# A change to a kernel

A Trainium2 kernel in raw Bass. Each change is traced through the code before it is run; then its result is given, and at the end why.

## The inputs

From the reference program:

~~~python
D_MODEL = 1024
BATCH = 1
SEQ = 256
DEPTH = 2
MLA_HEADS = 8
MLA_NOPE = 64
MLA_ROPE = 32
MLA_V = 64
MLA_QK = MLA_NOPE + MLA_ROPE
MLA_Q_RANK = 256
MLA_KV_RANK = 128
ROPE_THETA = 10000.0
Q_BLOCK = 128
MOBA_HEADS = 8
MOBA_HEAD_DIM = 64
MOBA_W = MOBA_HEADS * MOBA_HEAD_DIM
MOBA_BLOCK = 256
MOBA_TOPK = 3
MOBA_Q_CHUNK = 16
S5_GROUP = 16
S5_GROUPS = D_MODEL // S5_GROUP
S5_STATE = 64
S5_CHUNK = 128
DT_MIN = 1e-3
DT_MAX = 1e-1
D_FF = 4 * D_MODEL
EPS = 1e-6
N_EVEN = (DEPTH + 1) // 2
N_ODD = DEPTH // 2
IN_SIZES = [MLA_Q_RANK, MLA_KV_RANK, MLA_ROPE, MOBA_W, MOBA_W, MOBA_W]
IN_COLS = sum(IN_SIZES)
IN_SPLITS = [int(v) for v in np.cumsum(IN_SIZES)[:-1]]
MIX_WIDTH = MLA_HEADS * MLA_V + MOBA_W
DEPTH_2 = 1
D_MIX = D_MODEL
CONV_CH = D_MIX // 2
CONV_GROUPS = 8
CONV_K = 3
N_HEADS = 8
N_KV_HEADS = 2
HEAD_DIM = 64
ATTN_WIDTH = N_HEADS * HEAD_DIM
KV_WIDTH = N_KV_HEADS * HEAD_DIM
IN_WIDTH = 3 * CONV_CH + ATTN_WIDTH + 2 * KV_WIDTH
WINDOW = 128
BLOCK = 128
def setup_inputs(seed=0):
    out = dict(first_inputs(seed))
    for name, value in second_inputs(seed + 1).items():
        if name != "x":
            out[name + "_2"] = value
    return out
def setup_inputs(seed=0):
    import zlib
    import numpy as np
    out = dict(_drawn_inputs(seed))
    spreads = {}
    factors = {'mix_norm_g': 5.642,
     'g_cq': 8.0,
     'g_ckv': 8.0,
     'g_qn_mla': 8.0,
     'g_kn_mla': 8.0,
     'g_qn_moba': 8.0,
     'g_kn_moba': 8.0,
     'lam_re': 64.0,
     'lam_im': 30.368,
     'log_dt': 34.544,
     'b_re': 40.392,
     'b_im': 41.152,
     'c_re': 42.0,
     'c_im': 40.736,
     'b_ada_2': 3.953,
     'norm1_g_2': 2.674,
     'q_norm_g_2': 8.0,
     'k_norm_g_2': 8.0,
     'sinks_2': 200.0,
     'rel_bias_2': 11.591,
     'conv_out_g_2': 102.439,
     'attn_out_g_2': 100.492,
     'norm2_g_2': 30.16,
     'ffn_norm_g': 4.872,
     'peer_wq_2': 3.788,
     'peer_keys_2': 3.868,
     'peer_u_2': 4.853,
     'peer_v_2': 3.876}
    for name, (base, spread) in spreads.items():
        noise = np.random.default_rng([zlib.crc32(name.encode()), seed]).standard_normal(out[name].shape)
        drawn = base * np.exp(spread * noise) if base else spread * noise
        out[name] = jnp.asarray(drawn.astype(out[name].dtype))
    for name, factor in factors.items():
        out[name] = (out[name] * factor).astype(out[name].dtype)
    return out
~~~

## The kernel

This version passes the check below. Parts that the changes do not touch are left out, as marked.

~~~python
import math
from contextlib import ExitStack
import concourse.bass as bass
from concourse import mybir
import numpy as np
ALU = mybir.AluOpType
ACT = mybir.ActivationFunctionType
AX = mybir.AxisListType
F32 = mybir.dt.float32
F32R = mybir.dt.float32r
U32 = mybir.dt.uint32
I32 = mybir.dt.int32
NEG = -1.0e30
EPS = 1e-6
UNIT = 1024
NRAW = 4
NDEEP = 8
CUT = 512
# ... lines 19 to 25 stand in the diff
OFF_GB = OFF_XR + 2048
OFF_HN = OFF_GB + 2048
OFF_SM = OFF_HN + 2048
def small_layout():
    cols = [("ident", 128), ("mixg", 16), ("lre", 32), ("lim", 32), ("ldt", 32), ("cmask", 128), ("iota", 128), ("bones", 128), ("ones", 1), ("eps", 1),
            ("cos", 32), ("sin", 32), ("iota16", 16), ("starts", 16), ("i32", 32),
# ... lines 32 to 35 left out
    at, out = 0, {}
# ... lines 37 to 40 left out
SML, SMN = small_layout()
# ... lines 42 to 47 left out
    at, out = 0, []
    for first, last, width in ((0, 1, 16), (1, 4, 8), (4, 8, 4), (8, 16, 1)):
# ... lines 50 to 56 left out
        self.sem, self.n, self.at = sem, 0, {}
# ... lines 58 to 66 left out
class Bank(Signal):
    def take(self, e, *use):
        if self.n:
            e.wait_ge(self.sem, self.n)
        self(*use)
# ... lines 72 to 80 left out
    for _ in main:
# ... lines 82 to 92 left out
    for _ in steps:
# ... lines 94 to 97 left out
def build_in(ctx, nc, T, out):
    ar = ctx.enter_context(nc.sbuf_tensor("arena", [128, WORDS], F32))
# ... lines 100 to 114 left out
    parts_in = sem("parts_in")
# ... lines 116 to 121 left out
    mm_done = signal("matmul_done")
    u_done = signal("up_units_done")
    bank = [signal(f"bank{i}_empty", Bank) for i in range(8)]
# ... lines 125 to 128 left out
    copied = signal("copied")
# ... lines 130 to 151 left out
    pick_v = signal("pick_vector")
# ... lines 153 to 159 left out
    def V(off, *dims, p0=0, p1=128):
        n = 1
        for d in dims:
            n *= d
        ap = ar[p0:p1, off:off + n]
        if len(dims) == 2:
            ap = ap.rearrange("p (a b) -> p a b", a=dims[0])
        elif len(dims) == 3:
            ap = ap.rearrange("p (a b c) -> p a b c", a=dims[0], b=dims[1])
        return ap
    def sm(name, p1=128):
        o, n = SML[name]
        return ar[0:p1, OFF_SM + o:OFF_SM + o + n]
    def B(ap, shape):
        return ap.to_broadcast(list(shape))
    def pb(i, *dims):
        n = 1
        for d in dims:
            n *= d
        ap = ps[i][:, 0:n]
        if len(dims) == 2:
            ap = ap.rearrange("p (a b) -> p a b", a=dims[0])
        elif len(dims) == 3:
            ap = ap.rearrange("p (a b c) -> p a b c", a=dims[0], b=dims[1])
        return ap
    places = {}
    def stat(name, n):
        if name not in places:
            places[name] = sum(m for _, m in places.values()), n
            assert sum(m for _, m in places.values()) <= NST - 32
        o = OFF_ST + places[name][0]
        return ar[:, o:o + n]
# ... lines 192 to 195 left out
    for layer in range(2):
        plan += [(f"ff1_{layer}", T["w_ff1"][layer, u], UNIT, 2) for u in range(32)]
        plan += [(f"ff2_{layer}", T["w_ff2"][layer, u], UNIT, 2) for u in range(32)]
        if layer == 0:
            plan += [("w_glu", T["w_glu"][u], UNIT, 2) for u in range(16)]
    plan += [("w_qkv", T["w_qkv0"][u], UNIT, 2) for u in range(4)]
    plan += [("w_qkv", T["w_qkv1"][u], 512, 2) for u in range(4)]
    plan += [("w_conv", T["w_conv"][u], UNIT, 2) for u in range(12)]
    plan += [("w_out", T["w_out"][u], UNIT, 2) for u in (0, 2, 3, 4, 6, 1, 7, 5)]
    plan += [("peer_wq", T["peer_wq"][u], UNIT, 2) for u in range(16)]
    plan += [("peer_u", T["peer_u"][u], UNIT, 0) for u in range(128)]
    plan += [("peer_v", T["peer_v"][u], UNIT, 2) for u in range(128)]
    chunks = [(i, c) for i, x in enumerate(plan) for c in range(x[3])]
    end = {}
    for n, (i, _) in enumerate(chunks):
        end[plan[i][0]] = n + 1
    last_cut = {i: n for n, (i, _) in enumerate(chunks)}
    len_of = {name: sum(plan[i][0] == name for i, _ in chunks) for name in end}
    first_u = next(i for i, x in enumerate(plan) if x[0] == "peer_u")
    first_v = next(i for i, x in enumerate(plan) if x[0] == "peer_v")
    DEEP = (23552, OFF_GB + 1024, OFF_HN, OFF_HN + 1024)
    def raw_place(i):
        m = i - first_v
        turn, k = divmod(m, NDEEP)
        if m < 0:
            return OFF_RING + (i % NRAW) * UNIT, ring_in[i % NRAW], i // NRAW + 1, i - NRAW
        if k < NDEEP - NRAW:
            return DEEP[k], deep_in[k], turn + 1, i - NDEEP if turn else None
        r = (first_v + k) % NRAW
# ... lines 225 to 230 left out
        _, landed, count, _ = raw_place(i)
# ... lines 232 to 237 left out
        i, _ = chunks[n]
# ... lines 239 to 242 left out
    ident = sm("ident")
# ... lines 244 to 316 left out
    def groups(gens):
        first, last = {0: 24, 4: 23, 6: 28, 2: 33}, {4: 29, 0: 28, 6: 32, 2: 37}
# ... lines 319 to 356 left out
    ADA_PARTS = (2, 5, 0, 1, 3, 4)
# ... lines 358 to 362 left out
    def ada_column(n):
        part, k = ADA_PARTS[n // 8], n % 8
# ... lines 365 to 382 left out
    i32, d_rows, g_rows = V(SK, 32), V(SK + 32, 32), V(SK + 64, 32)
# ... lines 384 to 394 left out
    ident4 = sm("ident").rearrange("p (c j) -> p j c", j=4)
# ... lines 396 to 401 left out
    def s5_bent(b):
        return V(OFF_HN + 512 * b, 8, 64)
    def s5_turns(b):
        n = OFF_GB - SROT
        o = SROT - 20480 + 512 * b
        return V(20480, 2, n)[:, :, o:o + 512]
    X = V(0, 128, ND)
# ... lines 409 to 429 stand in the diff
        return 1 + 250 * (n - N_LATE) // (N_PASS - N_LATE)
    qp = V(QP, 16, 256)
    scs = V(SCO, 2, 16, 128)
    keys = V(18432, 16, 128)
    def score_bank(t, b):
        return 2 + (2 * b + 1 - t) % 4
    SEL, SEL2 = 13312, 10240
# ... lines 437 to 441 left out
    PW, PJ = V(SEL2, 128), V(SEL2 + 128, 128)
    PM, PJf = V(SEL2 + 256, 128), V(SEL2 + 384, 128)
    STEP, PX, PY = V(OFF_HN + 1024, 8, 16), V(OFF_HN + 1152, 128), V(OFF_HN + 1280, 128)
    RIA = [V(SEL2 + 512 + 128 * m, 128) for m in range(3)]
    SUM = V(SEL2 + 896, 8)
    TMP = [V(OFF_HN + 256 * m, 256) for m in range(2)]
    PICK_ROWS, PICK_EXP, PICK_END = 12, {1: 18, 0: 53}, {1: 23, 0: 54}
    iaT, ibT, gT = V(OFF_GB, 256), V(OFF_GB + 256, 256), V(OFF_GB + 512, 256)
    nib, ng = V(OFF_GB + 768, 64, 2), V(OFF_GB + 896, 64, 2)
    iota = sm("iota")
    ONES_AT = (OFF_HN, OFF_HN + 1024, 23552)
    def one_hots(s):
        o = ONES_AT[s % len(ONES_AT)]
        return V(o, 4, 128), V(o + 512, 4, 128)
    def one_hot_by(s, k):
        if k == 0:
            return "vector"
        return "pool" if k == 1 or k == 2 and s % 2 else "scalar"
    def spread_steps():
        n_left, s, emptied, known, late, due, queue = 4 * (64 - N_EARLY // 2), 0, 0, N_EARLY // 2, None, [], []
        n_spread = ND // 4
        i, row = 0, N_BETWEEN
# ... lines 464 to 498 left out
    def sync_program(e):
        e.dma_start(V(OFF_SM, SM_FIRST), T["small"][:, 0:SM_FIRST]).then_inc(small_in, 16)
        e.wait_ge(x_in[0], 16)
        for i, (_, source, _, _) in enumerate(plan):
# ... lines 503 to 513 left out
            if i == 2:
                e.dma_start(V(OFF_SM + SM_FIRST, SMN - SM_FIRST), T["small"][:, SM_FIRST:SMN]).then_inc(rest_in, 16)
            elif i == 5:
                e.dma_start(V(RANK, 2, 768), T["w_uq"].rearrange("k p n -> p k n")).then_inc(rank_in, 16)
                e.dma_start(V(RANK + 1536, 1024), T["w_ukv"]).then_inc(rank_in, 16)
    def tensor_program(e):
        at = dict(n=0)
        def mm(o, l, r, start, stop):
            return e.matmul(o, l, r, start=start, stop=stop)
        def three(o, l, r, start, stop):
# ... lines 524 to 666 left out
        def heads_T(src, nh, d, rows, *key):
            for b in range((nh + 3) // 4):
                bk = head_bank(*key, b)
                if b == 0:
                    e.wait_ge(*scaled["heads", rows])
# ... lines 672 to 693 left out
        def attention(name, att, ready):
            def scores(u):
# ... lines 696 to 701 left out
                if c["bias"] is None:
                    if u == 0:
                        e.wait_ge(*copied["mask"])
# ... lines 705 to 956 left out
        def group_rms(c, at_row):
# ... lines 958 to 974 left out
            for n in range(4):
                for g in range(2):
                    ins = mm(pb(bk, 4, 128)[64 * g:64 * g + 64, n, :], B(wide[:, n, g:g + 1], [128, 64]), ident, True, True)
            ins.then_inc(*mm_done("group_wide", c))
            yield
        def scores(b):
# ... lines 981 to 983 left out
            for t in (1, 0):
                bk = score_bank(t, b)
                bank[bk].take(e, "key_scores", t, b)
                for m in range(4):
                    ins = mm(pb(bk, 4, 128)[:, m, :], qp[:, 4 * b + m, t * 128:(t + 1) * 128], keys[:, 4 * b + m, :],
                             True, True)
                ins.then_inc(*mm_done("key_scores", t, b))
        def pick():
            for t in (1, 0):
# ... lines 993 to 998 stand in the diff
                for m in range(3):
                    ins = e.transpose(pb(6, 4, 128)[:, m, :], RIA[m], ident)
                ins.then_inc(*turned("picked", t))
                if t == 1:
# ... lines 1003 to 1008 stand in the diff
            w = raw(first_u + u).rearrange("p (k n) -> p k n", k=8)
            e.wait_ge(*raw_in(first_u + u))
            src = hT5
            if u == 0:
                e.wait_ge(*bank[7]["norm", 5])
            elif u == U_COPY:
                e.wait_ge(*copied["u input"])
            if u >= U_COPY:
                src = hU
            if m == 0:
                bank[j % 2].take(e, "u", j)
            for k in range(8):
                ins = mm(pb(j % 2, 2, ND)[:, m, :], w[:, k, :], src[:, k, 0:ND], k == 0, k == 7)
# ... lines 1022 to 1025 left out
        def rows_of_h():
            e.wait_ge(*bank[7]["norm", 5])
            for n in range(4):
                bk, first, half = row_bank[n], 192 + 32 * (n // 2), n % 2
                bank[bk].take(e, "rows", n)
                for k in range(4):
                    for sg in range(4):
                        ins = mm(pb(bk, 4, 128)[32 * sg:32 * sg + 32, k, :], hT5[:, 4 * half + k, first:first + 32],
                                 ident, True, True)
                ins.then_inc(*mm_done("rows", n))
            e.wait_ge(*copied["part input"])
            for n in range(4, 6):
                bk = row_bank[n]
                bank[bk].take(e, "rows", n)
# ... lines 1040 to 1051 stand in the diff
        def down_T(name):
            for j in range(63):
                hi, both_parts = HQ[j % 4][0], HQB[:, j % 4]
                for m in range(2):
                    first = j == 0 and m == 0
                    if (j, m) in ROW_SUMS:
                        row_sums(*ROW_SUMS[j, m])
                    for hf in range(2):
# ... lines 1060 to 1062 left out
                        for b in ((0, 2, 3, 1) if first else range(4)):
                            k, cols = 4 * hf + b, slice(128 * b, 128 * b + 128)
                            if first:
                                bank[k].take(e, name)
                            mm(pb(k, 2, ND), h[:, cols], both_parts[:, m, :, 0:ND], first, False)
                            ins = mm(pb(k, 2, ND)[:, 0, :], l[:, cols], hi[:, m, 0:ND], False, False)
                        ins.then_inc(*w_used())
            down_T_last(name)
        def down_T_last(name):
# ... lines 1072 to 1078 left out
            for hf in range(2):
                for b in range(4):
                    k, cols = 4 * hf + b, slice(128 * b, 128 * b + 128)
                    for m in range(2):
                        h, l = piece(2 * m + hf)
# ... lines 1084 to 1090 stand in the diff
                for t in range(2):
                    bk = 4 * hf + t
                    for k in range(4 * hf, 4 * hf + 4):
                        e.wait_ge(*bank[k]["peer_v"])
                    bank[bk].take(e, "out", t, hf)
                    for kk in range(4):
                        ins = e.transpose(ps[bk][:, 128 * kk:128 * kk + 128],
                                          row_out[:, 4 * hf + kk, 128 * t:128 * t + 128], ident)
# ... lines 1099 to 1101 left out
        for _ in range(9):
            mm(pb(2, 4, 128)[:, 0, :], zeros, zeros, True, True)
# ... lines 1104 to 1128 left out
        for n, _ in enumerate(steps):
# ... lines 1130 to 1187 left out
    def vector_program(e):
        at = dict(n=0, cut=0, last=end["peer_wq"] - 1)
        def tt(o, a, b, op):
            return e.tensor_tensor(o, a, b, op)
        def ts(o, a, s1, s2, op0, op1=None):
            return e.tensor_scalar(o, a, s1, s2, op0, op1) if op1 is not None else e.tensor_scalar(o, a, s1, None, op0)
        def stt(o, a, s, b, op0, op1):
            return e.scalar_tensor_tensor(out=o, in0=a, scalar=s, in1=b, op0=op0, op1=op1)
# ... lines 1196 to 1222 left out
        def norm_scale(s, t):
# ... lines 1224 to 1227 left out
            ts(scale_at(s)[:, t, :], ident, ss, None, ALU.mult).then_inc(*diagonal("norm", s, t))
# ... lines 1229 to 1283 left out
        def rope_products(src, nh, name):
# ... lines 1285 to 1291 left out
            tt(m[3], x2, c, ALU.mult).then_inc(*roped(name, "products"))
        def rope_sums(src, nh, name):
            x1, x2, m = rope_parts(src, nh)
            e.wait_ge(*roped[name, "products"])
            tt(x1, m[0], m[1], ALU.subtract)
            tt(x2, m[2], m[3], ALU.add).then_inc(*roped(name))
        def heads_sum(n, d, sq_at, event):
            r = stat(f"heads {event}", n)
            e.wait_ge(*squared["heads", event])
            e.tensor_reduce(r, V(sq_at, n, d), AX.X, ALU.add).then_inc(*stats("heads_sum", event))
            e.wait_ge(*stats["heads_sum", event])
            ts(r, r, 1.0 / d, EPS, ALU.mult, ALU.add).then_inc(*stats("heads_var", event))
        def heads_scale(src, n, d, event):
# ... lines 1305 to 1308 left out
            tt(src, src, B(r.unsqueeze(2), [128, n, d]), ALU.mult).then_inc(*scaled("heads", event))
# ... lines 1310 to 1347 left out
        def attention(name, att):
            def mask(u):
# ... lines 1350 to 1353 left out
                if c["bias"] is None:
                    e.tensor_reduce(nm, sp, AX.X, ALU.max, negate=True).then_inc(*masked(name, u))
# ... lines 1356 to 1366 left out
            def norm(u):
# ... lines 1368 to 1370 left out
                else:
                    e.wait_ge(*exped[name, u])
                    tt(dn, dn, att.SE[:, u, :], ALU.add).then_inc(*shared(name, "sum", u))
                    e.wait_ge(*shared[name, "sum", u])
# ... lines 1375 to 1391 left out
        def add_to_x(bk, t, j, event, gate=None):
# ... lines 1393 to 1444 left out
        def ada_end():
            e.wait_ge(*ada_v["piece", N_ADA - 1])
            mod = modT.rearrange("p r k -> p (r k)")
            tt(mod, mod, sm("bada"), ALU.add).then_inc(*ada_v("mod"))
            tt(last_gate, last_gate, sm("bgate"), ALU.add).then_inc(*ada_v("last gate"))
# ... lines 1450 to 1464 left out
        def ffn(layer, side=iter(())):
# ... lines 1466 to 1485 left out
            e.memset(stat(f"norm{s + 1}", 5)[:, 2:3], EPS).then_inc(*stats("eps", s + 1))
# ... lines 1487 to 1506 left out
        def s5_tables():
# ... lines 1508 to 1545 left out
            for h in range(2):
                tt(skip[h], B(i32.unsqueeze(1), [128, 16, 32]),
                   B(d_rows[:, 16 * h:16 * h + 16].unsqueeze(2), [128, 16, 32]), ALU.mult).then_inc(*tab_v("skip", h))
# ... lines 1549 to 1553 left out
            e.tensor_copy(Ei[:, :, 1:2], trow(FI).unsqueeze(2)).then_inc(*tab_v("turn", 0))
# ... lines 1555 to 1583 left out
            for jj in range(4):
                rows = slice(32 * jj, 32 * jj + 32)
# ... lines 1586 to 1671 left out
        def conv_chunk(c):
# ... lines 1673 to 1677 left out
            stt(y[:, 1:256], cg[:, 0:255], cw[:, 1, c:c + 1], y[:, 1:256], ALU.mult, ALU.add).then_inc(*conv_v("tap1", c))
            e.wait_ge(*conv_v["tap1", c])
            stt(y[:, 2:256], cg[:, 0:254], cw[:, 0, c:c + 1], y[:, 2:256], ALU.mult, ALU.add).then_inc(*conv_v("tap0", c))
# ... lines 1681 to 1745 left out
        def pick(t):
            if t == 0:
                e.wait_ge(*pick_v["gates", 1])
# ... lines 1749 to 1781 left out
            stt(PX, PM, 40.0, PX, ALU.is_ge, ALU.add).then_inc(*pick_v("place sum", t))
            e.wait_ge(*pick_v["place sum", t])
# ... lines 1784 to 1791 left out
            for which, pf, row, op in ((0, PM, "starts", ALU.is_ge), (1, PJf, "iota16", ALU.is_equal)):
                if which == 1:
                    e.wait_ge(*pick_v["split_f", t])
                for q in range(2):
                    r, h4 = slice(64 * q, 64 * q + 64), slice(4 * q, 4 * q + 4)
                    tt(EQ[:, r, :], B(pf[:, r].unsqueeze(2), [128, 64, 16]),
                       B(sm(row).unsqueeze(1), [128, 64, 16]), op).then_inc(*pick_v("eq", t, which, q))
# ... lines 1799 to 1807 left out
                    if t == 0 and which == 0 and q == 0:
                        e.wait_ge(*mm_done["parts"])
                        e.wait_ge(*pick_v["rows"])
                    e.tensor_reduce(RIA[which][:, r], EQ[:, r, :], AX.X, ALU.add).then_inc(*pick_v("sum", t, which, q))
                    e.wait_ge(*pick_v["sum", t, which, q])
                    yield
            R3 = RIA[2].rearrange("p (h k) -> p h k", h=8)
            tt(R3, TV, B(TV[:, :, 0:1], [128, 8, 16]), ALU.subtract).then_inc(*pick_v("less_max", t))
            yield
            e.wait_ge(*exped["gates", t])
            e.tensor_reduce(SUM, R3, AX.X, ALU.add).then_inc(*pick_v("gate_sum", t))
# ... lines 1819 to 1821 left out
            tt(R3, R3, B(SUM.unsqueeze(2), [128, 8, 16]), ALU.mult).then_inc(*pick_v("gates", t))
# ... lines 1823 to 1827 left out
        def one_hot(s):
            oa, ob = one_hots(s)
            if s >= len(ONES_AT):
                e.wait_ge(*mm_done["spread", s - len(ONES_AT)])
# ... lines 1832 to 1846 left out
        def u_late(j, to):
            bk = j % 2
            w = V(OFF_SCR, 2, 256)[:, :, 0:to]
            xs = X[:, 2 * j:2 * j + 2, :]
            e.wait_ge(*bank[bk]["u", j])
            tt(xs[:, :, 0:to], xs[:, :, 0:to], w, ALU.mult).then_inc(*gated("u", j))
        def row_indices():
            for g in range(2):
                old, s = slice(64 + 32 * g, 96 + 32 * g), slice(32 * g, 32 * g + 32)
                for sg in range(4):
# ... lines 1857 to 1883 stand in the diff
                own = slice(ROW_FIRST[g], ROW_FIRST[g + 1])
                products = row_a[:, own]
                e.wait_ge(*bent["rows", g])
                tt(products, products, row_g[:, own], ALU.mult).then_inc(*rows_v("gated", g))
                e.wait_ge(*rows_v["gated", g])
            e.wait_ge(gather_in[n % 4], 16 * (n // 4 + 1))
            if kind == "u":
                ins = e.scalar_tensor_tensor(out=slot, in0=slot, scalar=1.0, in1=row_h[g], op0=ALU.mult,
                                             op1=ALU.mult, accum_out=a)
            elif p in ROW_FIRST:
                ins = ts(row_acc[g], slot, a, None, ALU.mult)
            else:
                e.wait_ge(*rows_v["pass", nth["v", p - 1]])
                ins = stt(row_acc[g], slot, a, row_acc[g], ALU.mult, ALU.add)
# ... lines 1898 to 1906 left out
        for ks, last in (((0,), 0), ((1,), 1), ((2, 3), 2), ((4, 5), 3)):
# ... lines 1908 to 1912 left out
        for k, _ in enumerate(lin_tok()):
            if k == 4:
                mean_square(0)
            elif k == 5:
                e.wait_ge(*got_rest)
                for n, d in (("gqmla", 96), ("gqmoba", 64), ("qng", 64)):
                    ts(sm(n), sm(n), float(d) ** -0.5, None, ALU.mult).then_inc(*gains(n))
                ts(less_sinks, sm("sinks"), -1.0, None, ALU.mult).then_inc(*gains("sinks"))
# ... lines 1921 to 1934 left out
        for k, _ in enumerate(lin_tok()):
            next(side, None)
            if k == 6:
                e.wait_ge(w_used.sem, end["w_in3"])
                e.tensor_copy(mask_r, B(sm("cmask").unsqueeze(1), [128, 2, 128])).then_inc(*masked("mask"))
        run(side)
        for n, _ in enumerate(attention("mixer0", mla_moba)):
# ... lines 1942 to 1945 left out
        for _ in range(3):
# ... lines 1947 to 1952 left out
        stt(gsc, modT[:, 1, :], 1.0, sm("n1g"), ALU.add, ALU.mult).then_inc(*gains("norm1"))
# ... lines 1954 to 1974 left out
        stt(gsc, modT[:, 3, :], 1.0, sm("n2g"), ALU.add, ALU.mult).then_inc(*gains("norm2"))
# ... lines 1976 to 1985 left out
        for i, _ in enumerate(pick(0)):
# ... lines 1987 to 2016 left out
        for k in range(8):
            e.wait_ge(*copied["row_out", k])
# ... lines 2019 to 2026 left out
    def scalar_program(e):
        at = dict(n=0, cut=0, last=end["peer_wq"] - 1)
        def act(o, a, f, **k):
            return e.activation(o, a, f, **k)
        def copy(o, a):
            return e.activation(o, a, ACT.Copy)
# ... lines 2033 to 2035 left out
        def cut_ahead():
            while at["cut"] <= min(at["n"] + AHEAD, at["last"]):
# ... lines 2038 to 2043 left out
                copy(cut_places(n)[0], raw_piece(n)).then_inc(*hi_cut())
# ... lines 2045 to 2082 left out
        def norm(s, gain, shift):
# ... lines 2084 to 2087 left out
            for k in range(8):
                if k % 2 == 0:
                    e.wait_ge(*shifted["norm", s, k])
                    copy(HH[:, k, :], hT[:, k, :]).then_inc(*ahi_cut("norm", s, k))
# ... lines 2092 to 2094 left out
                else:
                    e.wait_ge(*bank[4 + k // 2]["norm", s])
                    copy(HH[:, k, :], hT[:, k, :]).then_inc(*ahi_cut("norm", s, k))
# ... lines 2098 to 2111 left out
        def in_block(j, cut=0):
            n = in_w[j]
            def done():
                e.wait_ge(w_used.sem, end[f"w_in{j}"])
                if j == 3:
                    copy(ident_r, ident).then_inc(*copied("mask"))
                if j == 0:
                    e.wait_ge(*stats["norm_rs", 0])
                for t in range(2):
                    act(proj[:, t, 512 * j:512 * j + n], pb(in_bank[j] + t, n), ACT.Copy,
                        scale=stat("norm0", 3)[:, t:t + 1]).then_inc(bank[in_bank[j] + t].sem, 1)
# ... lines 2123 to 2137 left out
        def rank_rows():
            for hf in range(2):
                e.wait_ge(*mm_done["ukv", hf])
                for t in range(2):
                    bk = 6 * t + hf
                    copy(kv[:, t, hf * 512:(hf + 1) * 512], pb(bk, 512)).then_inc(bank[bk].sem, 1)
# ... lines 2144 to 2148 left out
            for t in range(2):
                for hf in range(2):
                    bk = 2 + 2 * t + hf
                    copy(qm[:, t, hf * 384:(hf + 1) * 384], pb(bk, 384)).then_inc(bank[bk].sem, 1)
# ... lines 2153 to 2160 left out
        def scale_heads(src, n, d, sq_at, event, before=None):
# ... lines 2162 to 2180 left out
        def prepare():
# ... lines 2182 to 2186 left out
            ins.then_inc(*copied("mla k"))
            yield
            e.wait_ge(*copied["mla k"])
# ... lines 2190 to 2216 left out
        def attention(name, att):
# ... lines 2218 to 2230 left out
            def probs(u):
                bk = 2 + u % 2
                if u % 2 == 1 or name != "mixer0":
# ... lines 2234 to 2236 left out
                    copy(att.p(u), pb(bk, att.units[u]["K"] // 64, 128)).then_inc(bank[bk].sem, 1)
            def result(u):
                bk = 4 + u % 2
                e.wait_ge(*mm_done[name, "values", u])
                if name == "mixer0":
                    copy(att.units[u]["o"][0], ps[bk][:, 0:128]).then_inc(*ahi_cut("mixed0", u))
                else:
                    copy(att.units[u]["o"], ps[bk][:, 0:128]).then_inc(bank[bk].sem, 1)
# ... lines 2245 to 2259 left out
        def ada_fetch(n):
            if n < N_ADA:
                if n >= 4:
                    e.wait_ge(*ada_v["piece", n - 4])
                e.dma_start(ada_slot(n), T["w_ada"][n]).then_inc(ada_in[n % 4], 16)
        def cut_pair(name, j, src, ready):
# ... lines 2266 to 2268 left out
            copy(HQ[j % 4][0][:, :, 0:src.shape[2]], src).then_inc(*ahi_cut(name, j))
# ... lines 2270 to 2397 left out
        def s5_decay(b):
# ... lines 2399 to 2401 left out
            copy(decay[b % 2][:, :, 1:64],
                 B(trow(R4)[:, 8 * b:8 * b + 8].unsqueeze(2), [128, 8, 63])).then_inc(*tab_a("decay", b))
        def s5():
            def chunks_u(b):
                bk = 6 + b % 2
                e.wait_ge(*mm_done["s5_u", b])
                copy(chunk_u[:, 8 * b:8 * b + 8, :], pb(bk, 8, 64)).then_inc(bank[bk].sem, 1)
# ... lines 2409 to 2424 left out
        def gelu_high(b):
            e.wait_ge(*mm_done["s5_turned", b])
            copy(HH[:, 2 * b:2 * b + 2, :], pb(6 + b % 2, 2, 256)).then_inc(*ahi_cut("glu", b))
        def glu():
            for j in range(2):
                def gates(j=j):
                    e.wait_ge(w_used.sem, end["w_glu"] - 16 + 8 * j)
                    for t in range(2):
# ... lines 2433 to 2435 left out
                        act(V(OFF_HN + 1024 * t, 512), pb(bk, 512), ACT.Sigmoid).then_inc(bank[bk].sem, 1)
# ... lines 2437 to 2447 left out
        def qkv(j, n, begun=0):
            def done():
                e.wait_ge(w_used.sem, end["w_qkv"] - 8 * (1 - j))
                for t in range(2):
                    copy(pj2[:, t, 512 * j:512 * j + n], pb(2 * j + t, n)).then_inc(bank[2 * j + t].sem, 1)
            return lin_tok(done, begun)
        def conv():
            for j in range(6):
# ... lines 2456 to 2459 left out
                copy(cvT[:, 2 * j:2 * j + 2, :], pb(bk, 2, 256)).then_inc(bank[bk].sem, 1)
# ... lines 2461 to 2480 left out
        def group_rms(c, src, at_row, ready):
            r = stat(f"group{c}", 8)
# ... lines 2483 to 2487 left out
            act(r, pb(bk, 8), ACT.Sqrt, bias=sm("eps")).then_inc(bank[bk].sem, 1)
# ... lines 2489 to 2493 left out
            copy(HH[:, c:c + 2, :], src).then_inc(*ahi_cut("mixed1", c))
        def pick():
            R3 = RIA[2].rearrange("p (h k) -> p h k", h=8)
            for t in (1, 0):
# ... lines 2498 to 2510 stand in the diff
                bk = score_bank(t, b)
                e.wait_ge(*mm_done["key_scores", t, b])
                copy(scs[:, t, 4 * b:4 * b + 4, :], pb(bk, 4, 128)).then_inc(bank[bk].sem, 1)
        def one_hot(s):
            oa, ob = one_hots(s)
            if s >= len(ONES_AT):
                e.wait_ge(*mm_done["spread", s - len(ONES_AT)])
# ... lines 2518 to 2528 left out
        def copy_rest(waiting):
            for s, cols in waiting:
                if cols < 128:
# ... lines 2532 to 2534 left out
                    copy(X[:, cols:128, 4 * s:4 * s + 4], gv[:, cols:128, :]).then_inc(bank[bk].sem, 1)
            waiting.clear()
        def u_early(j):
            e.wait_ge(*u_done["unit", 2 * j + 1])
            act(X[:, 2 * j:2 * j + 2, :], pb(j % 2, 2, ND), ACT.Gelu_apprx_tanh).then_inc(bank[j % 2].sem, 1)
        scratch = dict(used=None)
        def u_late(j, to):
            bk = j % 2
            e.wait_ge(*u_done["unit", 2 * j + 1])
            if to < ND:
                ins = act(X[:, 2 * j:2 * j + 2, to:ND], pb(bk, 2, ND)[:, :, to:ND], ACT.Gelu_apprx_tanh)
            if to > 0:
                if scratch["used"] is not None:
                    e.wait_ge(*gated["u", scratch["used"]])
# ... lines 2549 to 2557 stand in the diff
        def row_gelu(g):
            products = row_a[:, ROW_FIRST[g]:ROW_FIRST[g + 1]]
            e.wait_ge(*rows_v["pass", nth["u", ROW_FIRST[g + 1] - 1]])
            act(products, products, ACT.Gelu_apprx_tanh).then_inc(*bent("rows", g))
        for t in range(2):
            e.dma_start(xr[:, t, :], T["x"][128 * t:128 * t + 128, :]).then_inc(x_in[t], 16)
        for k, last in ((0, 1), (2, 2), (4, 3)):
            cut_x(0, (k, k + 1))
            at["last"] = last
            cut_ahead()
        at["last"] = end["peer_wq"] - 1
        cut_x(0, (6, 7))
        for k, _ in enumerate(in_block(0)):
            if k == 2:
                squares(0, lambda t: e.wait_ge(x_in[t], 16), [hn[:, 0], hn[:, 1]])
            elif k == 4:
# ... lines 2574 to 2602 left out
        for _ in range(3):
# ... lines 2604 to 2633 left out
        for j in range(8):
# ... lines 2635 to 2638 left out
            copy(qp[:, 2 * j:2 * j + 2, :], pb(j % 2, 2, 256)).then_inc(bank[j % 2].sem, 1)
# ... lines 2640 to 2645 left out
                next(side, None)
            u_early(j)
        run(side)
        e.wait_ge(*turned["picked", 0])
        for h in range(2):
# ... lines 2651 to 2657 stand in the diff
            elif j == 1:
                e.wait_ge(*gated["u", 63])
        for what, *a in spread_steps():
            if what == "units":
                copy_rest(waiting)
            elif what == "row" and a[0] in after_products:
                row_gelu(after_products[a[0]])
            elif what == "cut":
                at["last"] = end["peer_wq"] + 1
                cut_ahead()
            elif what == "first":
                copy_rest(waiting)
                cut_pair("peer_v", 0, X[:, 0:2, :], ready)
            elif what == "ones":
# ... lines 2672 to 2679 left out
        for k in range(8):
# ... lines 2681 to 2683 left out
            act(row_out[:, k, ND:256], ps[k][:, 2 * ND:2 * ND + N_ROWS], ACT.Copy,
                scale=last_gate[:, k:k + 1]).then_inc(*copied("row_out", k))
# ... lines 2686 to 2691 left out
    def gpsimd_program(e):
        def tt(o, a, b, op):
            return e.tensor_tensor(o, a, b, op)
# ... lines 2695 to 2803 left out
        e.dma_start(V(SROT, 1024), T["b5"]).then_inc(ssm_in, 16)
        e.dma_start(V(SOWN + 2048, 512), T["g5"]).then_inc(ssm_in, 16)
        e.dma_start(V(SROT + 1024, 1024), T["c5"]).then_inc(ssm_in, 16)
        e.dma_start(V(SK, 100), T["k5"]).then_inc(ssm_in, 16)
# ... lines 2808 to 2817 left out
        e.dma_start(V(OFF_GB, 1024), T["gb"]).then_inc(gate_bias_in, 16)
        e.dma_start(cond_rows, T["c_rows"]).then_inc(cond_in, 16)
        e.wait_ge(*mm_done["s5_y", 3])
        e.dma_start(V(WB, 2048), T["wbias"]).then_inc(win_in, 16)
        e.dma_start(V(WB + 2048, 256), T["wmask"]).then_inc(win_in, 16)
# ... lines 2823 to 2827 left out
        for u in range(2):
            e.dma_start(keys[:, 8 * u:8 * u + 8, :], T["keys"][u].rearrange("p (a b) -> p a b", a=8)).then_inc(keys_in, 16)
# ... lines 2830 to 2832 left out
            e.wait_ge(*bank[6 + j % 2]["conv", j])
            tt(cg, cg, hh, ALU.mult).then_inc(*conv_p("product", c))
            e.wait_ge(*conv_v["tap0", c])
            tt(y, y, bg, ALU.mult).then_inc(*conv_p("gated", c))
# ... lines 2837 to 2843 stand in the diff
            if n >= 4:
                e.wait_ge(*rows_v["pass", n - 4])
            e.indirect_dma_start(row_slot(n), None, T[f"{kind}_rows"],
                                 bass.IndirectOffsetOnAxis(ap=row_at[:, p:p + 1].bitcast(U32), axis=0)
                                 ).then_inc(gather_in[n % 4], 16)
        def one_hot(s):
            oa, ob = one_hots(s)
            if s >= len(ONES_AT):
                e.wait_ge(*mm_done["spread", s - len(ONES_AT)])
# ... lines 2853 to 2857 left out
        e.wait_ge(*pick_v["rows"])
# ... lines 2859 to 2878 left out
    for _, program in programs:
# ... lines 2880 to 2915 left out
def _arrays(a):
# ... lines 2917 to 2931 left out
    sml["i32"] = np.tile(np.eye(32, dtype=f), (4, 1))
# ... lines 2933 to 2976 left out
    own = (p[:, None] // 64 == np.arange(2)[None, :]).astype(f)
# ... lines 2978 to 2984 left out
    dist = p[:, None] + 128 - np.arange(256)[None, :]
    r["wbias"] = a["rel_bias_2"][_bucket(np.maximum(dist, 0))].transpose(0, 2, 1).reshape(128, 2048)
    r["wmask"] = np.where((dist >= 0) & (dist < 128), 0.0, NEG).astype(f)
    r["peer_wq"] = _units_T(a["peer_wq_2"][0])
    r["keys"] = a["peer_keys_2"][0].transpose(3, 1, 0, 2).reshape(128, 2, 1024).transpose(1, 0, 2)
# ... lines 2990 to 2998 stand in the diff
def kernel(**inputs):
    import concourse.bacc as _bacc
    from concourse import mybir as _mybir
    from concourse.bass_utils import run_bass_kernel_spmd as _run
    nc = _bacc.Bacc("TRN2", target_bir_lowering=False, num_devices=1)
    arrays = _arrays({k: np.asarray(v) for k, v in inputs.items()})
    T = {}
    feed = {}
    for name, v in arrays.items():
        feed[f"in_{name}"] = v
        T[name] = nc.dram_tensor(f"in_{name}", v.shape, _mybir.dt.from_np(v.dtype), kind="ExternalInput").ap()
    out = nc.dram_tensor("out_0", (1, 256, 1024), F32, kind="ExternalOutput").ap()
    build(nc, T, out)
    r = _run(nc, [feed], core_ids=[0])
    return r.results[0]["out_0"]
~~~

## The check

Each version is built for the chip and then run in the instruction-level simulator with its race detector on. The run must end, and the outputs must be finite and agree with the reference within bounds. A version can fail by a data race, a semaphore race, a deadlock, NaN or inf, wrong values, a read of memory that it has not written, or a refusal by the build. The simulator fills memory that was never written with NaN and refuses most reads of bytes that still belong to an earlier tile. The race detector takes semaphore waits and drains, with what follows from them, as order. Queue order serves between TensorE's matmuls and transposes, except in the row-tile case below; on another engine it does not order a compute instruction's write after an earlier compute instruction's read, whatever the distance. It also counts as data races, when nothing orders them, two engines on one PSUM bank and 32-partition quadrant, reads included; two matmuls from different row tiles of one tiling mode into one bank and quadrant; and two Pool instructions in which different Q7 cores both read or both write the same 16 partitions, the cores being counted from each operand's start partition. A wait on an engine's compute instruction covers its earlier compute instructions. Most reads of SBUF or PSUM bytes last written under another tensor's name are refused, padding included.

## Change 1, to the kernel above

~~~diff
--- before.py
+++ after.py
@@ -19,7 +19,9 @@
 NHL = 4
 AHEAD = 3
 N_EARLY = 42
-ND = 176
+ND = 168
+LAST_ROWS = 8
+LAST_PARTS = 128 // LAST_ROWS
 OFF_X = 0
 OFF_RING = 32768
 OFF_XR = OFF_RING + NRAW * UNIT
@@ -409,21 +411,23 @@
     hT5 = V(20480, 8, 256)
     QP, SCO = 28672, 24576
     hU = V(SCO, 8, ND)
-    row_h = [V(SCO + 2048, 1024), V(SCO + 3072, 1024), V(128 * ND, 1024)]
+    row_h = [V(SCO + 2048, 1024), V(SCO + 3072, 1024), V(22528, 1024), V(128 * ND, 1024)]
     row_acc, row_out = row_h, V(0, 8, 256)
-    ROW_SUMS = {(24, 0): (0, 16), (58, 0): (1, 48)}
-    ROW_FIRST = (0, 32, 64, 80)
-    N_ROWS = ROW_FIRST[3]
-    row_at, row_g, row_a = [stat(f"rows {n}", N_ROWS) for n in ("at", "gates", "products")]
-    part_rows, part_own, part_sum = sm("cmask"), sm("bones")[:, 0:8], sm("bones")[:, 8:72]
-    part_h = V(12288, 8, 128)
+    ROW_FIRST = (0, 32, 64, 80, 80 + LAST_ROWS)
+    ROW_SUMS = {(24, 0): (0, LAST_ROWS + 16), (48, 0): (1, LAST_ROWS + 48), (60, 0): (2, LAST_ROWS)}
+    N_ROWS = ROW_FIRST[4]
+    row_g, row_a = [stat(f"rows {n}", N_ROWS) for n in ("gates", "products")]
+    row_at = V(OFF_SM + SML["lre"][0], 96)[:, 0:N_ROWS]
+    part_rows, part_own, part_sum = sm("cmask"), sm("bones")[:, 0:8], sm("bones")[:, 8:24]
+    last_own, last_sum = sm("bones")[:, 24:24 + LAST_PARTS], sm("bones")[:, 24 + LAST_PARTS:24 + LAST_PARTS + LAST_ROWS]
+    part_h, last_h, last_rows = V(12288, 8, 128), V(8192, 8, 128), V(9728, 128)
     passes = [("u", p) for p in range(N_ROWS)] + [("v", p) for p in range(N_ROWS)]
     nth = {x: n for n, x in enumerate(passes)}
-    N_PASS, N_FIRST, N_BETWEEN, N_LATE, N_ONES = len(passes), 16, 23, 92, 3
+    N_PASS, N_FIRST, N_BETWEEN, N_LATE, N_ONES = len(passes), 16, 23, 100, 3
     U_COPY = N_EARLY + 4
     def row_group(p):
-        return sum(p >= f for f in ROW_FIRST[1:3])
-    row_bank = (6, 7, 2, 3, 4, 5)
+        return sum(p >= f for f in ROW_FIRST[1:4])
+    row_bank = (6, 7, 2, 3, 4, 5, 6, 7)
     def row_slot(g):
         return V(QP + 1024 * (g % 4), 1024)
     def pass_step(n):
@@ -993,6 +997,8 @@
                 for n in range(PICK_END[t]):
                     if t == 1 and n == PICK_ROWS:
                         rows_of_h()
+                    elif t == 1 and n == PICK_ROWS + 6:
+                        last_rows_of_h()
                     yield
                 e.wait_ge(*pick_v["gates", t])
                 bank[6].take(e, "picked", t)
@@ -1003,6 +1009,8 @@
                     e.wait_ge(parts_in, 32)
                     bank[7].take(e, "parts")
                     mm(pb(7, 384), part_rows, V(SEL2 + 512, 384), True, True).then_inc(*mm_done("parts"))
+                    bank[5].take(e, "last parts")
+                    mm(pb(5, 384), last_rows, V(SEL2 + 512, 384), True, True).then_inc(*mm_done("last parts"))
                 yield
         def u_unit(j, m):
             u = 2 * j + m
@@ -1040,12 +1048,19 @@
                 for k in range(4):
                     ins = mm(pb(bk, 4, 128)[:, k, :], part_h[:, 4 * (n % 2) + k, :], ident, True, True)
                 ins.then_inc(*mm_done("rows", n))
+        def last_rows_of_h():
+            for n in range(6, 8):
+                bk = row_bank[n]
+                bank[bk].take(e, "rows", n)
+                for k in range(4):
+                    ins = mm(pb(bk, 4, 128)[:, k, :], last_h[:, 4 * (n % 2) + k, :], ident, True, True)
+                ins.then_inc(*mm_done("rows", n))
         def row_sum(g, at, k):
             n, o = ROW_FIRST[g + 1] - ROW_FIRST[g], 2 * ND + at
             if k == 0:
                 e.wait_ge(*rows_v["pass", nth["v", ROW_FIRST[g + 1] - 1]])
             mm(ps[k][:, o:o + n], row_acc[g][:, 128 * k:128 * k + 128],
-               sm("i32") if g < 2 else part_sum[:, 48:64], False, False)
+               (sm("i32"), sm("i32"), part_sum, last_sum)[g], False, False)
         def row_sums(g, at):
             for k in range(8):
                 row_sum(g, at, k)
@@ -1084,7 +1099,7 @@
                         mm(pb(k, 2, ND)[:, 0, :], l[:, cols], hi[:, m, 0:ND], False, False)
                         ins = mm(pb(k, 2, ND), h[:, cols], both_parts[:, m, :, 0:ND], False, m == 1)
                         if m == 0:
-                            row_sum(2, 0, k)
+                            row_sum(3, 0, k)
                     ins.then_inc(*mm_done("down bank", k))
         def back_to_tokens():
             for hf in range(2):
@@ -1857,27 +1872,37 @@
                     new, cols = slice(32 * sg, 32 * sg + 32), slice(32 * sg, 32 * sg + 32)
                     stt(row_a[new, s], RIA[1][old, cols], 128.0, RIA[0][old, cols], ALU.mult, ALU.add)
                     e.tensor_copy(row_g[new, s], RIA[2][old, cols])
-            s = slice(64, 80)
+            s, last = slice(64, 80), slice(80, N_ROWS)
             own, three = V(OFF_HN + 512, 3, 8, 16), V(OFF_HN + 896, 3, 16)
+            own2, three2 = V(9216, 3, LAST_PARTS, LAST_ROWS), V(9600, 3, LAST_ROWS)
             e.wait_ge(*mm_done["parts"])
             for m in range(3):
                 ins = tt(own[:, m], pb(7, 3, 128)[:, m, :].rearrange("p (a b) -> p a b", a=8),
                          B(part_own.unsqueeze(2), [128, 8, 16]), ALU.mult)
             ins.then_inc(bank[7].sem, 1)
+            e.wait_ge(*mm_done["last parts"])
+            ins = tt(own2, pb(5, 3, LAST_PARTS, 128 // LAST_PARTS),
+                     B(last_own.unsqueeze(1).unsqueeze(3), [128, 3, LAST_PARTS, 128 // LAST_PARTS]), ALU.mult)
+            ins.then_inc(bank[5].sem, 1)
             e.wait_ge(*bank[7]["parts"])
             for m in range(3):
                 ins = e.tensor_reduce(three[:, m, :], own[:, m].rearrange("p a b -> p b a"), AX.X, ALU.add)
             ins.then_inc(*pick_v("parts"))
+            e.wait_ge(*bank[5]["last parts"])
+            e.tensor_reduce(three2, own2.rearrange("p m a b -> p m b a"), AX.X, ALU.add).then_inc(*pick_v("last parts"))
             e.wait_ge(*pick_v["parts"])
             stt(row_a[:, s], three[:, 1, :], 128.0, three[:, 0, :], ALU.mult, ALU.add)
-            e.tensor_copy(row_g[:, s], three[:, 2, :]).then_inc(*pick_v("row_numbers"))
+            e.tensor_copy(row_g[:, s], three[:, 2, :])
+            e.wait_ge(*pick_v["last parts"])
+            stt(row_a[:, last], three2[:, 1, :], 128.0, three2[:, 0, :], ALU.mult, ALU.add)
+            e.tensor_copy(row_g[:, last], three2[:, 2, :]).then_inc(*pick_v("row_numbers"))
             e.wait_ge(*pick_v["row_numbers"])
             e.tensor_copy(row_at.bitcast(U32), row_a).then_inc(*pick_v("rows"))
         def row_pass(n):
             kind, p = passes[n]
             g, slot, a = row_group(p), row_slot(n), row_a[:, p:p + 1]
             if n == 0:
-                for k in range(6):
+                for k in range(8):
                     e.wait_ge(*bank[row_bank[k]]["rows", k])
                 e.wait_ge(*pick_v["rows"])
             if kind == "v" and p in ROW_FIRST:
@@ -2498,13 +2523,20 @@
                 for n in range(PICK_EXP[t]):
                     if t == 1 and n == PICK_ROWS - 2:
                         copy(part_h.rearrange("p k (a b) -> p k a b", a=8),
-                             B(hT5[:, :, ND:ND + 16].unsqueeze(2), [128, 8, 8, 16])).then_inc(*copied("part input"))
+                             B(hT5[:, :, 176:192].unsqueeze(2), [128, 8, 8, 16]))
+                        copy(last_rows.rearrange("p (a b) -> p a b", a=LAST_PARTS),
+                             B(ident[:, ND - 128:48].unsqueeze(1), [128, LAST_PARTS, LAST_ROWS]))
+                        copy(last_h.rearrange("p k (a b) -> p k a b", a=LAST_PARTS),
+                             B(hT5[:, :, ND:176].unsqueeze(2),
+                               [128, 8, LAST_PARTS, LAST_ROWS])).then_inc(*copied("part input"))
                     if t == 1 and n == PICK_ROWS + 4:
-                        rows_of_h()
+                        rows_of_h(range(6))
                     yield
                 e.wait_ge(*pick_v["less_max", t])
                 act(R3, R3, ACT.Exp).then_inc(*exped("gates", t))
-                for _ in range(PICK_END[t] + 1 - PICK_EXP[t]):
+                for n in range(PICK_END[t] + 1 - PICK_EXP[t]):
+                    if t == 1 and n == 2:
+                        rows_of_h(range(6, 8))
                     yield
         def scores(b):
             for t in (1, 0):
@@ -2549,9 +2581,9 @@
                 scratch["used"] = j
                 ins = act(V(OFF_SCR, 2, 256)[:, :, 0:to], pb(bk, 2, ND)[:, :, 0:to], ACT.Gelu_apprx_tanh)
             ins.then_inc(bank[bk].sem, 1)
-        def rows_of_h():
+        def rows_of_h(ns):
             e.wait_ge(*pick_v[("axis", 1, 14), 4, 1])
-            for n in range(6):
+            for n in ns:
                 e.wait_ge(*mm_done["rows", n])
                 half = slice(512 * (n % 2), 512 * (n % 2) + 512)
                 copy(row_h[n // 2][:, half], pb(row_bank[n], 512)).then_inc(bank[row_bank[n]].sem, 1)
@@ -2651,7 +2683,7 @@
             ins = copy(hU[:, 4 * h:4 * h + 4, :], hT5[:, 4 * h:4 * h + 4, 0:ND])
         ins.then_inc(*copied("u input"))
         waiting = []
-        after_products = {nth["u", ROW_FIRST[g + 1] - 1] + 2: g for g in range(3)}
+        after_products = {nth["u", ROW_FIRST[g + 1] - 1] + 2: g for g in range(4)}
         def ready(j):
             if j == 0:
                 e.wait_ge(*gated["spread", ND // 4 - 1])
@@ -2837,7 +2869,7 @@
         for c in (6, 2):
             e.wait_ge(*mm_done["group_wide", c])
         e.dma_start(part_rows, T["part_rows"]).then_inc(parts_in, 16)
-        e.dma_start(sm("bones")[:, 0:72], T["part_own"]).then_inc(parts_in, 16)
+        e.dma_start(sm("bones")[:, 0:24 + LAST_PARTS + LAST_ROWS], T["part_own"]).then_inc(parts_in, 16)
         lows(5)
         def gather(n):
             kind, p = passes[n]
@@ -2990,9 +3022,11 @@
     u = a["peer_u_2"][0].reshape(128, 128, 8, 128)
     r["peer_u"] = u.transpose(1, 3, 2, 0).reshape(128, 128, 1024)
     r["peer_v"] = a["peer_v_2"][0].reshape(128, 128, 1024).transpose(1, 0, 2)
-    r["part_rows"] = (p[:, None] == ND - 128 + p[None, :] % 16).astype(f)
+    r["part_rows"] = (p[:, None] == 48 + p[None, :] % 16).astype(f)
     r["part_own"] = np.concatenate([p[:, None] // 16 == np.arange(8)[None, :],
-                                    ND - 128 + p[:, None] % 16 == np.arange(64)[None, :]], 1).astype(f)
+                                    p[:, None] % 16 == np.arange(16)[None, :],
+                                    p[:, None] // LAST_ROWS == np.arange(LAST_PARTS)[None, :],
+                                    p[:, None] % LAST_ROWS == np.arange(LAST_ROWS)[None, :]], 1).astype(f)
     r["u_rows"] = a["peer_u_2"][0].reshape(128, 128, 1024).transpose(1, 0, 2).reshape(16384, 1024)
     r["v_rows"] = r["peer_v"].reshape(16384, 1024)
     return {k: np.ascontiguousarray(v) for k, v in r.items()}
~~~

### Trace

1. Hunks in order.
 - `ND` 176→168; `LAST_ROWS`=8, `LAST_PARTS`=16.
 - Layout: `row_h` gets four entries, with a fourth row group of 8. `row_at` moves onto the small inputs `lre`..`ldt`. `last_own`, `last_sum`, `last_h`, `last_rows` are new; `N_LATE` is 100, and `row_bank` gains 6 and 7.
 - Tensor `pick`: `last_rows_of_h()` at step 18 and a "last parts" matmul into bank 5; the function itself; `row_sum` picks among four selectors; the final sum uses group 3.
 - Vector `row_indices`: `own2`, `three2`, bank 5 release; `row_pass` waits for eight row banks.
 - Scalar `pick`: three input copies, and `rows_of_h(range(6))`, then `rows_of_h(range(6, 8))`.
 - `after_products` over 4 groups; the `part_own` DMA width; the host arrays.

2. Token cover. Dense columns are 0..167, the last group 168..175, the part group 176..191, the first two groups 192..255. `ident[:, ND - 128:48]` is columns 40..47, eight wide, repeated 16 times to 128: tokens 168..175. Host `part_rows` uses 48 + p%16, tokens 176..191. The cover closes. `part_own` has 8+16+16+8 = 48 columns, and the DMA width is 24+16+8 = 48.

3. Output columns. `ROW_SUMS` puts group 0 at 24..55, group 1 at 56..87, group 2 at 8..23; the last call `row_sum(3, 0, k)` fills 0..7. Together this is 88 = `N_ROWS`. The bank offset is 2·168 = 336, ending at 424 of 512 fp32. The first matmul of each bank starts the group, so these columns' bits are clear and the first row sum overwrites, as the PSUM page of the Trainium skill describes. The selector widths 32, 32, 16, 8 match n. Closed.

4. `row_at`: `lre`, `lim`, `ldt` are three neighbours of 32 words in the layout, so 96 words hold 88 columns. `e.tensor_copy(row_at.bitcast(U32), row_a)` writes it before `pick_v["rows"]`, on which the gather queue waits. The remaining s5 readers of those inputs stand in omitted lines; s5 precedes the second block. No fault is visible.

5. Banks 5, 6, 7. Tensor step 12 writes row banks 6,7,2,3,4,5; scalar step 16 empties them. `last_rows_of_h` takes 6 and 7 again, waiting on those releases; scalar releases them once more in `rows_of_h(range(6, 8))`. "picked" then takes 6, "parts" 7, "last parts" 5, and vector releases 7 and 5. Does scalar step 16 depend on tensor step 18? It needs `mm_done["rows", 0..5]`, from step 12 only. No cycle.

6. New vector operands. `own2` is 3·16·8 = 384 words at 9216..9599, `three2` 24 words at 9600, `last_rows` 9728..9855, `last_h` 8192..9215. These are disjoint from one another, from `SEL2` at 10240 and from `part_h` at 12288. Early units fill X columns 0..41, ending at 42·168 = 7056. `tt(own2, pb(5, ...), ...)` has a single PSUM tensor input, and the reduce waits on `bank[5]["last parts"]`. The copy of `last_rows` and `last_h` ends with `copied("part input")`, which `rows_of_h` on the tensor queue awaits before the later matmuls. Closed.

7. Now the words of `row_h`. Before, `V(128 * ND, 1024)` was 22528..23551. Now entry 2 is written out as 22528, and entry 3, `V(128 * ND, 1024)`, evaluates to 128·168 = 21504, so it holds 21504..22527. X ends exactly at 21504. But `hT5 = V(20480, 8, 256)` covers 20480..22527, and its slice k=4 begins at 20480 + 4·256 = 21504. Entry 3 is therefore exactly `hT5[:, 4:8, :]`.

8. Is `hT5` dead when entry 3 is first written? The write is `copy(row_h[n // 2][:, half], pb(row_bank[n], 512))` with n = 6, 7: half 0 lands on 21504..22015 and half 1 on 22016..22527. It happens in scalar `pick` for t = 1 at `if t == 1 and n == 2:` after the 18 first steps, around step 20. Token half t = 0, with 54 steps, still follows.

9. Readers after that. `u_unit` has `src = hT5`, replaced only by `if u >= U_COPY: src = hU`, where `U_COPY` = 46. The scalar fills `hU` by `ins = copy(hU[:, 4 * h:4 * h + 4, :], hT5[:, 4 * h:4 * h + 4, 0:ND])` only after `run(side)` and the wait on `turned["picked", 0]`. For h = 1 this copy reads the overwritten words. So units from 46 on certainly use row data in place of channels 512..1023: wrong values on every schedule.

10. Does anything order the overwrite with the tensor's unit reads? The scalar copy waits on `pick_v[("axis", 1, 14), 4, 1]` and `mm_done["rows", n]`; the latter covers matmuls issued up to tensor step 18. A later unit j takes `bank[j % 2]`, emptied by `u_early(j - 2)`. Suppose `u_early(q)` is the first one after the copy on the scalar queue. Units of pair q+2 onward are then ordered after the copy. Through `bank[j % 2]`, pairs q and q+1 wait only for `u_early(q - 2)` and `u_early(q - 1)`, earlier than the copy.

11. Could pairs q and q+1 both lie before the row matmuls on the tensor queue? The interleaving lines are omitted, but the picks on both queues step between units. With step 18 falling in pair a and the scalar's copy a few steps on, near `u_early(a)` or `u_early(a + 1)`, the remainder of pair a or pair a+1 is issued after the row matmuls and its `src[:, k, 0:ND]` for k = 4..7 is read with no wait on the copy. Semaphore waits supply no edge, and the banks differ (0 and 1 against 6 and 7). This is a read of SBUF unordered with a scalar write.

12. Remaining places. `row_h[2]` at 22528 keeps its old words. `row_h[0]` at 26624 stays above `hU`, which ends at 24576 + 1344 = 25920. `N_LATE` moves by 8 with `N_ROWS`, keeping 12 passes past the u rows. `after_products` has one entry for each of four groups. None changes the finding.

13. Weighing. The overlap of entry 3 with live `hT5` is certain, and by itself gives wrong values through `hU`. The race detector meets the same overlap earlier, in the early units that read `hT5` on the tensor queue while the scalar engine overwrites it. The exact interleaving is not printed, so wrong values remain the second possibility. The forecast is a data race on words 21504..22527.

Verdict before the run: it fails with a data race (chance of passing: 4 in 100).

### Result

The version failed with a data race.

~~~text
RaceCondition: Single-core race (core 0)
WRITE(arena) without proper synchronization with prior op READ(arena) which is PE instruction #5227, but this WRITE is only synchronized with PE instructions through #5222.
Prior Instruction I-16105 :  PE Matmult out=[dt.float32@ps1_set:[[512, 128], [1, 168]]] in=[dt.float32@arena_set+21504:[[44863, 128], [1, 168]], dt.float32@arena_set+35328:[[44863, 128], [1, 128]]] start_tensor_calc=False stop_tensor_calc=False tile_size=(128, 128) tile_position=(0, 0) 
Current Instruction I-3047 : ACT Activation wait:S[matmul_done]>=104 out=[dt.float32@arena_set+21504:[[44863, 128], [1, 512]]] in=[dt.float32@ps6_set:[[512, 128], [1, 512]], 0, 1, 0] func=ActivationFunctionType.Copy  update:S[bank6_empty]++1
~~~

## Trying a fix

Steps 7 to 11 found it: the 512-word ACT write at 21504 is entry 3's first half; PE #5227 reads `hT5`, while the write is synchronized only through #5222. The entry moves to the fourth gather slot, whose `qp` is dead; early gathers keep three slots.

~~~diff
--- before.py
+++ after.py
@@ -412,5 +412,5 @@
     QP, SCO = 28672, 24576
     hU = V(SCO, 8, ND)
-    row_h = [V(SCO + 2048, 1024), V(SCO + 3072, 1024), V(22528, 1024), V(128 * ND, 1024)]
+    row_h = [V(SCO + 2048, 1024), V(SCO + 3072, 1024), V(22528, 1024), V(QP + 3072, 1024)]
     row_acc, row_out = row_h, V(0, 8, 256)
     ROW_FIRST = (0, 32, 64, 80, 80 + LAST_ROWS)
@@ -429,6 +429,9 @@
         return sum(p >= f for f in ROW_FIRST[1:4])
     row_bank = (6, 7, 2, 3, 4, 5, 6, 7)
-    def row_slot(g):
-        return V(QP + 1024 * (g % 4), 1024)
+    def row_turn(n):
+        return (3, 1) if n == N_PASS - 1 else (n % 3, n // 3 + 1)
+    def row_slot(n):
+        k = row_turn(n)[0]
+        return V(128 * ND if k == 3 else QP + 1024 * k, 1024)
     def pass_step(n):
         return 1 + 250 * (n - N_LATE) // (N_PASS - N_LATE)
@@ -1912,5 +1915,5 @@
                 tt(products, products, row_g[:, own], ALU.mult).then_inc(*rows_v("gated", g))
                 e.wait_ge(*rows_v["gated", g])
-            e.wait_ge(gather_in[n % 4], 16 * (n // 4 + 1))
+            e.wait_ge(gather_in[row_turn(n)[0]], 16 * row_turn(n)[1])
             if kind == "u":
                 ins = e.scalar_tensor_tensor(out=slot, in0=slot, scalar=1.0, in1=row_h[g], op0=ALU.mult,
@@ -2873,10 +2876,16 @@
         lows(5)
         def gather(n):
+            if n > 0:
+                fetch(n - 1)
+            if n == N_PASS - 1:
+                fetch(n)
+        def fetch(n):
             kind, p = passes[n]
-            if n >= 4:
-                e.wait_ge(*rows_v["pass", n - 4])
+            back = 4 if n == N_PASS - 1 else 3
+            if n >= back:
+                e.wait_ge(*rows_v["pass", n - back])
             e.indirect_dma_start(row_slot(n), None, T[f"{kind}_rows"],
                                  bass.IndirectOffsetOnAxis(ap=row_at[:, p:p + 1].bitcast(U32), axis=0)
-                                 ).then_inc(gather_in[n % 4], 16)
+                                 ).then_inc(gather_in[row_turn(n)[0]], 16)
         def one_hot(s):
             oa, ob = one_hots(s)
~~~

Entry 3 leaves `hT5`; `key_scores`, the printed reader of `qp`, precedes the waited row matmuls. Each gather moves one call later, so waits keep their distance; the final one takes 21504, dead by then. Slot counts match in both programs. The main risk is the left-out Pool schedule: without a gather ahead of its pass, vector and Pool would deadlock. Another fault may also have been hidden by the early stop. Chance of passing: 52 in 100.

The patched version passed the check.

The pass confirms that moving entry 3 off `hT5` cures the race in the simulator; the patched version was not run on a chip. "early gathers keep three slots" is too narrow: every gather but the last now shares three slots, where there were four. "Each gather moves one call later" is false of the last, which stays at its own call. The Pool call order, and the place of `key_scores` before the row matmuls on the tensor queue, were guesses at left-out lines.

## Why change 1 failed

The rule, from the check and the message, is that a write on one engine must be ordered after another engine's earlier read of the same words, by waits or drains and what follows from them; a wait on the reading engine that stops short of the read does not give that order.

Before change 1 the expression `V(128 * ND, 1024)`, with `ND = 176`, gave 22528, just past `hT5`, so the row copies met no live reader there.

A chip would be harmed by the code itself: the later copy of `hT5` channels 512..1023 into `hU` would take row data on any schedule (not run).

The trace in hindsight. The forecast was right and by the real cause. Step 7 decided it, and steps 8 to 11 supplied the live readers and the missing order.

One slip is in step 8: "with 54 steps" is `PICK_END[0]`. Scalar yields 53 + 2 = 55 times for t = 0, and tensor yields 54 plus a closing one. Nothing depended on it.

Step 11 rested on left-out interleaving; the message settles it, with an odd pair's read past the covered instructions. Step 4 left the s5 readers of `lre`..`ldt` open; the patched version keeps `row_at` there, so the simulator saw no fault.

The second fault, `hU` filled from overwritten words (step 9), was not run. The patched version lacks it, since entry 3 is at `QP + 3072`, which is 31744.

To carry over. When a change alters a size that also serves as an address, such as `128 * ND`, recompute every buffer placed by it and check which tensors still occupy those words, and whether the new writer is ordered after their last readers.
